# A change to a kernel

A Trainium2 kernel in raw Bass. Each change is traced through the code before it is run; then its result is given, and at the end why.

## The inputs

From the reference program:

~~~python
D_MODEL = 1024
BATCH = 1
SEQ = 128
DEPTH = 1
DEC_BATCH = 1
DEC_SEQ = 256
PAST_LEN = 128
GRID_W = 64
HY_WIDTH = D_MODEL // 4
RG_WIDTH = D_MODEL // 4
HG_WIDTH = D_MODEL // 4
RET_WIDTH = D_MODEL - HY_WIDTH - RG_WIDTH - HG_WIDTH
HY_ORDER = 2
HY_SHORT = 3
HY_EMB = 33
HY_BANDS = (HY_EMB - 1) // 2
HY_FFN = 64
HY_DECAY_TARGET = 1e-2
HY_DECAY_SHORT = 0.3
HY_DECAY_LONG = 1.5
RG_HEADS = 8
RG_HEAD_DIM = RG_WIDTH // RG_HEADS
RG_CONV = 4
RG_C = 8.0
HG_HEADS = 4
HG_DK = HG_WIDTH // HG_HEADS
HG_DV = HG_WIDTH // HG_HEADS
HG_CHUNK = 32
RET_HEADS = 4
RET_DH = RET_WIDTH // RET_HEADS
RET_CHUNK = 64
ROPE_BASE = 10000.0
N_EXPERTS = 16
N_GROUPS = 4
E_PER_GROUP = N_EXPERTS // N_GROUPS
TOP_K = 2
D_EXPERT = 512
N_MOD = 6
EPS = 1e-6
PROJ_SPLITS = ((HY_ORDER + 1) * HY_WIDTH, RG_WIDTH, RG_WIDTH,
               HG_WIDTH, HG_WIDTH, HG_WIDTH, HG_WIDTH, HG_WIDTH,
               RET_WIDTH, RET_WIDTH, RET_WIDTH, RET_WIDTH)
PROJ_WIDTH = sum(PROJ_SPLITS)
~~~

The reference program's inputs, by name, type and shape:

~~~text
x_prompt: float32 [1, 128, 1024]
x_sample: float32 [1, 256, 1024]
state_rglru: float32 [1, 1, 2, 256]
state_hgrn: float32 [1, 1, 2, 4, 64, 64]
state_ret: float32 [1, 1, 2, 4, 64, 64]
c: float32 [1, 1024]
c_ctx: float32 [1024]
norm1: float32 [1, 1024]
norm2: float32 [1, 1024]
norm_final: float32 [1024]
w_ada: float32 [1, 1024, 6144]
b_ada: float32 [1, 6144]
w_in: float32 [1, 1024, 3584]
w_out: float32 [1, 1024, 1024]
hy_conv_w: float32 [1, 3, 768]
hy_conv_b: float32 [1, 768]
hy_w1: float32 [1, 33, 64]
hy_b1: float32 [1, 64]
hy_w2: float32 [1, 64, 64]
hy_b2: float32 [1, 64]
hy_w3: float32 [1, 64, 1024]
hy_d: float32 [1, 2, 256]
rg_conv_w: float32 [1, 4, 256]
rg_conv_b: float32 [1, 256]
rg_wa: float32 [1, 2, 8, 32, 32]
rg_ba: float32 [1, 2, 256]
rg_wx: float32 [1, 2, 8, 32, 32]
rg_bx: float32 [1, 2, 256]
rg_lambda: float32 [1, 2, 256]
hg_lb: float32 [1, 2, 256]
hg_norm: float32 [1, 256]
ret_decay: float32 [1, 2, 4]
w_router: float32 [1024, 16]
router_bias: float32 [16]
w_gate: float32 [1, 16, 1024, 512]
w_up: float32 [1, 16, 1024, 512]
w_down: float32 [1, 16, 512, 1024]
~~~

## The kernel

This version passes the check below. Parts that the changes do not touch are left out, as marked.

~~~python
import math
from contextlib import ExitStack
import numpy as np
import concourse.bass as bass
from concourse import mybir
ALU = mybir.AluOpType
ACT = mybir.ActivationFunctionType
AX = mybir.AxisListType
F32 = mybir.dt.float32
I32 = mybir.dt.int32
U8 = mybir.dt.uint8
F16 = mybir.dt.float16
P = 128
D = 1024
KT = D // P
CTX, LAT = 128, 256
TOK = CTX + LAT
NT = TOK // P
# ... lines 19 to 22 left out
ROWS = 96
# ... lines 24 to 28 left out
HYC = 256
# ... lines 30 to 35 left out
NLEV = len(LEVELS) + 1
# ... lines 37 to 43 left out
def shape_constants():
# ... lines 45 to 55 left out
    put("sel12", np.repeat(np.eye(ADA_CHUNKS), 2, axis=1))
# ... lines 57 to 103 left out
    put("selc", np.repeat(pick, P, axis=1))
# ... lines 105 to 109 left out
    deltas = np.abs(np.linspace(np.log(1e-2) / 1.5, np.log(1e-2) / 0.3, HYC))
# ... lines 111 to 117 left out
    win = np.concatenate(wins, 0).reshape(NT, P, HYC).transpose(1, 0, 2).reshape(P, NT * HYC)
# ... lines 119 to 125 left out
def backbone_step(nc, cols, A, O):
# ... lines 127 to 129 left out
    NS = 3
# ... lines 131 to 134 left out
    with ctx:
# ... lines 136 to 163 left out
        hgn = sb("hgn", [P, HYC])
# ... lines 165 to 183 left out
        RGG = mb("RGG", [P, 2, TOK])
        HQ = mb("HQ", [P, 2 * TOK])
        HX = mb("HX", [P, 2, 2 * TOK])
        HK = mb("HK", [P, 2, 2 * TOK])
        HTOT = mb("HTOT", [P, 2, 6])
        TMH = mb("TMH", [P, NT, 2 * HYC])
        HF = mb("HF", [P, 3, 2, 2, HYC])
        HNY = mb("HNY", [1, 2, 2, HYC])
# ... lines 192 to 212 left out
        W = t_at(1536, 1536).rearrange("p (d n) -> p d n", d=2)
# ... lines 214 to 226 left out
        ZT = t_at(3584, 768).rearrange("p (t n) -> p t n", t=2)
# ... lines 228 to 234 left out
        hf = HF[:, :, :, :, :].rearrange("p u r o c -> p (u r o c)")
        mask_in = hf[:, 0:NLEV * 2 * P]
# ... lines 237 to 254 left out
        G2 = eb("G2", [P, 2, D])
        gw = eb("gw", [P, NT, 2])
        lst = eb("lst", [P, NT * E], I32)
        rows = eb("rows", [P, NT, 2], I32)
# ... lines 259 to 262 left out
        GR = eb("GR", [P, 3, NT * NG])
        PS = eb("PS", [P, NT * NG, 6])
        SEL = eb("SEL", [P, E, P], F16)
        h2tok = [xe[0], xe[1], ye[0]]
        YG = [slot[3 + k][:, :, :].rearrange("p k n -> p (k n)")[:, 0:NT * D].rearrange("p (j n) -> p j n", j=NT)
              for k in range(2)]
        SO = xeTa[:, 0].rearrange("p k n -> p (k n)")[:, 0:2 * NT * P].rearrange("p (i n) -> p i n", i=2 * NT)
        yp = [y[:, 0:2 * PACK].rearrange("p (h c) -> p h c", h=2) for y in ye]
        NF = he[:, :, :].rearrange("p a n -> p (a n)")
        moe.close()
        XR = x_in
        psum = ctx.enter_context(nc.psum_tensor("psum", [P, 8, 512], F32))
        filled = [sem(f"filled{b}") for b in range(8)]
        emptied = [sem(f"emptied{b}") for b in range(8)]
        loaded = [sem(f"loaded{i}") for i in range(2 * NS)]
# ... lines 278 to 284 stand in the diff
            "ho_var", "hq_exp", "ht_filled", "ht_ready", "hy_done", "late_in", "lev_arg", "lev_exp",
            "lev_ready", "kl_zero", "logits_exp", "mod1", "n2_ready", "n2_rstd", "n2_sq", "n2_var", "nf_in", "pads",
            "pool_step", "qd", "res_in", "rg_a", "rg_b", "rg_b2", "rg_r", "rgo", "ro_gexp", "ro_ready",
            "ro_rstd", "ro_var", "rope", "route", "rs_ready", "rtail", "sc_zero", "sel", "sel_used", "siluc",
            "siluc_exp", "sp_abs", "sp_in", "sp_ready", "state_out", "states0", "u_ready", "up_done",
            "vec_in", "x1", "x2", "x_in", "x_rstd", "x_sq", "x_var", "xc_ready", "xe0", "xe1", "xn_ready",
            "xt_filled", "xt_ready", "y_out0", "y_out1", "ya", "yb", "z1")}
        block = ctx.enter_context(nc.Block())
        uses = {}
        def claim(eng, key):
            n = len(uses)
            uses[key] = n
            if n >= 8:
                eng.wait_ge(emptied[n % 8], n // 8)
            return psum[:, n % 8, :]
# ... lines 300 to 307 left out
        def taken(eng, key):
            n = uses[key]
            eng.wait_ge(emptied[n % 8], n // 8 + 1)
# ... lines 311 to 345 left out
        def _(pe):
            mm = nc.tensor.matmul
            tr = nc.tensor.transpose
            pe.wait_ge(s["first_in"], 16)
# ... lines 350 to 363 left out
            def ada_post(n):
                ada_seen.append(n)
                taken(pe, ("ada", n))
                if n // 2 in (2, 5):
                    for c in range(2):
                        o = claim(pe, ("adag", n, c))
                        mm(o[:, :], C("selc")[:, tile(c)], modrow[:, n % 2, :], start=True, stop=False)
                        fill(mm(o[:, :], C("sel12")[0:ADA_CHUNKS, 2 * n:2 * n + 1].to_broadcast([ADA_CHUNKS, P]),
                                bada[:, :], start=False, stop=True), ("adag", n, c))
                else:
                    o = claim(pe, ("adac", n))
                    for q in range(4):
                        mm(o[:, 2 * q:2 * q + 2], modrow[:, n % 2, tile(q)], C("pick"), start=True, stop=False)
                        last = mm(o[:, 2 * q:2 * q + 2], bada[:, tile(q)], C("sel12")[0:ADA_CHUNKS, 2 * n:2 * n + 2],
                                  start=False, stop=True)
                    fill(last, ("adac", n))
            ada(0)
            pe.wait_ge(s["filt_in"], 16 * N_FILT)
# ... lines 382 to 384 left out
            ada_post(0)
# ... lines 386 to 389 left out
            ada_post(1)
# ... lines 391 to 397 left out
            ada_post(2)
            pe.wait_ge(s["const_in"], 16)
            pe.wait_ge(s["fsq_ready"], 1)
            for g, js in enumerate(((0,), (1, 2))):
                o = claim(pe, ("fss", g))
                for q in range(2):
                    for j in js:
                        for d in range(2):
                            last = mm(o[:, q * HYC:q * HYC + HYC], C("ones"), FSQ[q][:, j, d * HYC:d * HYC + HYC],
                                      start=(j == js[0] and d == 0), stop=(j == js[-1] and d == 1))
                fill(last, ("fss", g))
            ada_post(3)
# ... lines 410 to 427 left out
            for g, js in enumerate(((0,), (1, 2))):
                o = claim(pe, ("fn", g))
                for j in js:
                    last = mm(o[0:1, :], C("alt"), FS[:, j, :], start=(j == js[0]), stop=(j == js[-1]))
                fill(last, ("fn", g))
# ... lines 433 to 446 left out
            for kt in range(KT):
                taken(pe, ("xT", kt))
# ... lines 449 to 453 left out
            for lev in range(NLEV):
# ... lines 455 to 474 left out
                if 1 <= lev <= 6:
                    ada_post(3 + lev)
# ... lines 477 to 487 left out
            for d in range(2):
                taken(pe, ("kt", d))
# ... lines 490 to 496 left out
            for par in range(2):
                for d in range(2):
                    taken(pe, ("lev", NLEV - 1, d, par))
                taken(pe, ("lev2", NLEV - 1, par))
            for j in range(NT):
                o = claim(pe, ("ho", j))
                first = True
                if j == 1:
                    for d in range(2):
                        taken(pe, ("hU", d))
# ... lines 507 to 531 left out
            pe.wait_ge(s["bd_ready"], 16 * 16)
# ... lines 533 to 539 left out
            def spectra(n):
                for u in range(3):
                    o = claim(pe, ("V", n, u))
                    for r in range(2):
                        last = dft(o[:, r * HYC:r * HYC + HYC], u, r, lambda j: VT[:, j, :])
                    fill(last, ("V", n, u))
                for u in range(3):
                    taken(pe, ("V", n, u))
# ... lines 548 to 567 left out
            for j in range(NT):
                taken(pe, ("vt", 0, j))
# ... lines 570 to 572 left out
            for j in range(NT):
                taken(pe, ("vt", 1, j))
            spectra(1)
            for i in range(4):
                taken(pe, ("in", 5, i))
# ... lines 578 to 600 left out
            taken(pe, "rkt")
# ... lines 602 to 606 left out
            for par in range(2):
                taken(pe, ("rsc", par))
            for j in range(NT):
                o = claim(pe, ("ro", j))
                first = True
                if j == 1:
                    for h in range(4):
                        taken(pe, ("rsl", h))
# ... lines 615 to 636 left out
            for t in range(2):
                taken(pe, ("hm", t))
            w = [chunk(pe, ("out", n)) for n in range(2)]
            banks = {}
            for j in range(NT):
                for n in range(2):
                    banks[j, n] = claim(pe, ("out", n, j))
                    for kt in range(KT - 2):
                        mm(banks[j, n][:, :], hT[:, kt, tile(j)], w[n][:, kt, :], start=(kt == 0), stop=False)
            turn("rm", RO, "ro_ready", 1)
            for t in range(2):
                taken(pe, ("rm", t))
            for j in range(NT):
                for n in range(2):
                    for kt in (KT - 2, KT - 1):
                        last = mm(banks[j, n][:, :], hT[:, kt, tile(j)], w[n][:, kt, :], start=False, stop=(kt == KT - 1))
# ... lines 653 to 661 stand in the diff
                    last = tr(o[:, tile(j)], h2tok[j][:, tile(kt)], ident)
                fill(last, ("x2T", kt))
            for kt in range(KT):
                taken(pe, ("x2T", kt))
            o = claim(pe, "logits")
            for j in range(NT):
                for kt in range(KT):
                    last = mm(o[:, j * E:j * E + E], hT[:, kt, tile(j)], wr[:, kt, :], start=(kt == 0),
                              stop=(kt == KT - 1))
            fill(last, "logits")
            for j in range(NT):
                for half in range(2):
                    o = claim(pe, ("h2", j, half))
# ... lines 675 to 680 stand in the diff
                for i in range(j + 1):
                    mm(o[:, j * E:j * E + E], C("triu") if i == j else C("ones"), RT[:, 6, i, :],
                       start=(i == 0), stop=(i == j))
            for i in range(NT):
                last = mm(o[:, NT * E:NT * E + E], C("ones"), RT[:, 6, i, :], start=(i == 0), stop=(i == NT - 1))
            fill(last, "places")
            o = claim(pe, "lst")
            for j in range(NT):
                pe.wait_ge(s["sel"], j + 1)
                for e in range(E):
                    last = mm(o[:, e:e + 1], SEL[:, e, :], tokid16[:, j:j + 1], start=(j == 0 and e == 0),
                              stop=(j == NT - 1), skip_group_check=True)
                if j < NT - 1:
                    last.then_inc(s["sel_used"], 1)
# ... lines 695 to 726 left out
            def experts(it, first, last_pair):
                for p in range(2):
# ... lines 729 to 750 left out
                    down(1, w).then_inc(s["down_done"], 1)
# ... lines 752 to 780 left out
            def link(ins):
                count[0] += 1
                ins.then_inc(s[name], 1)
                eng.wait_ge(s[name], count[0])
            return link
        @block.sync
        def _(sp):
# ... lines 788 to 790 left out
            for i, (kind, n) in enumerate(PRE):
# ... lines 792 to 796 left out
                if i == 0:
                    for dst, src in vec_loads[:N_VEC // 2]:
                        sp.dma_start(dst, src, allow_slow_non_contiguous=True).then_inc(s["vec_in"], 16)
# ... lines 800 to 802 left out
                    sp.wait_ge(s["filt_in"], 16 * N_FILT)
                if i == 2:
                    sp.dma_start(const[:, FIRST:], A["const"][:, FIRST:]).then_inc(s["const_in"], 16)
                    sp.dma_start(mask_in, A["masks"]).then_inc(s["mask_in"], 16)
# ... lines 807 to 809 left out
                    sp.dma_start(hgn[:, :], A["hg_norm"].to_broadcast([P, HYC])).then_inc(s["late_in"], 16)
            def load_expert(e, p, k, it, signal=None):
                w = (A["w_gate"], A["w_up"], A["w_down"])[k]
                dst = slot[NS * p + k]
                src = w[0, e] if isinstance(e, int) else w[0, bass.ds(e, 1)].rearrange("o a b -> (o a) b")
                if k == 2:
                    dst = dst[:, :, :].rearrange("p k n -> p (k n)").rearrange("p (k d) -> p k d", d=D)
                    src = src.rearrange("(k p) d -> p k d", p=P)
                else:
                    dst = dst[:, :, :]
                    src = src.rearrange("(k p) f -> p k f", p=P)
                sp.dma_start(dst, src).then_inc(loaded[NS * p + k] if signal is None else signal, 16)
# ... lines 822 to 829 left out
            with sp.Fori(1, E // 2) as it:
                for p in range(2):
                    for k, what in enumerate(("gate_done", "up_done", "down_done")):
                        sp.wait_ge(s[what], 2 * it + p - 1)
                        load_expert(2 * it + p, p, k, it)
            with sp.If(further(sp) > 0):
                sp.wait_ge(s["down_done"], E)
                for k in range(3):
                    load_expert(sp.value_load(further_passes[0:1, 1:2], min_val=0, max_val=E - 1), 0, k, 0, s["o_w"])
                with sp.Fori(1, OVER) as o:
                    sp.wait_ge(s["o_down"], o)
                    e = sp.value_load(further_passes[0:1, bass.ds(o + 1, 1)], min_val=0, max_val=E - 1)
# ... lines 842 to 844 left out
        def _(pool):
# ... lines 846 to 849 left out
            def rstd(kind, dst, src):
                pool.wait_ge(s[kind + "_var"], 1)
                n = src.shape[-1]
                g.tensor_tensor(dst, src, mhalf[:, 0:n], ALU.pow).then_inc(s[kind + "_rstd"], 1)
# ... lines 854 to 861 left out
            pool.wait_ge(s["mask_in"], 16)
            g.tensor_copy(mask[:, :, :, :].rearrange("p l d q -> p (l d q)"), mask_in).then_inc(s["mask_ready"], 1)
# ... lines 864 to 877 left out
            for k, name in enumerate(("rg_wa", "rg_wx")):
                for q in range(4):
                    r = slice(q * 32, q * 32 + 32)
                    for d in range(2):
                        pool.dma_start(BD[r, d, k, :, q * 32:q * 32 + 32],
                                       A[name][0, d].rearrange("(t q) i j -> q i t j", q=4)[q]).then_inc(s["bd_ready"], 16)
            take(pool, ("rg", 1, 1, 1))
            pool.dma_start(XR[:, 0, :], A["x_prompt"][0]).then_inc(s["res_in"], 16)
            pool.dma_start(XR[:, 1:3, :], A["x_sample"][0].rearrange("(j p) d -> p j d", p=P)).then_inc(s["res_in"], 16)
# ... lines 887 to 896 left out
            for j in range(NT):
                for half in range(2):
                    taken(pool, ("h2", j, half))
            for j in range(NT):
                pool.dma_start(A["h2_rows"][tile(j), :], h2tok[j][:, :]).then_inc(s["h2_out"], 16)
            taken(pool, "lst")
            pool.wait_ge(s["h2_out"], 16 * NT)
            for n in range(E):
                if n >= 2:
                    pool.wait_ge(s["xt_filled"], n - 1)
                g.indirect_dma_start(out=xe[n % 2][0:ROWS, :], out_offset=None, in_=A["h2_rows"],
                                     in_offset=bass.IndirectOffsetOnAxis(ap=lst[0:ROWS, n:n + 1], axis=0)
                                     ).then_inc(s[f"xe{n % 2}"], 16)
            with pool.If(further(pool) > 0):
                for o in range(OVER):
                    pool.wait_ge(s["o_lst"], o + 1)
                    pool.wait_ge(s["xt_filled"], E) if o == 0 else pool.wait_ge(s["o_xt"], o)
                    g.indirect_dma_start(out=xe[0][0:ROWS, :], out_offset=None, in_=A["h2_rows"],
                                         in_offset=bass.IndirectOffsetOnAxis(ap=lsto[0:ROWS, o:o + 1], axis=0)
                                         ).then_inc(s["o_xe"], 16)
                pool.wait_ge(s["o_out"], 32 * OVER)
            for p in range(2):
                pool.wait_ge(s[f"y_out{p}"], 32 * E // 2)
# ... lines 920 to 926 stand in the diff
            link = steps(act, "act_step")
            a = nc.scalar.activation
            act.dma_start(const[:, 0:FIRST], A["const"][:, 0:FIRST]).then_inc(s["first_in"], 16)
            for dst, src in vec_loads[N_VEC // 2:]:
                act.dma_start(dst, src, allow_slow_non_contiguous=True).then_inc(s["vec_in"], 16)
            act.dma_start(w1[0:HY_EMB, :], A["hy_w1"][0]).then_inc(s["filt_in"], 16)
            act.dma_start(w2[0:HY_FFN, :], A["hy_w2"][0]).then_inc(s["filt_in"], 16)
            act.dma_start(w3[0:HY_FFN, :], A["hy_w3"][0]).then_inc(s["filt_in"], 16)
            act.dma_start(b12[0:HY_FFN, 0:1], A["hy_b1"].rearrange("b n -> n b"),
                          allow_slow_non_contiguous=True).then_inc(s["filt_in"], 16)
            act.dma_start(b12[0:HY_FFN, 1:2], A["hy_b2"].rearrange("b n -> n b"),
                          allow_slow_non_contiguous=True).then_inc(s["filt_in"], 16)
            act.dma_start(z_t[0:HY_EMB, :], A["z_table"]).then_inc(s["filt_in"], 16)
            act.dma_start(win, A["window"].rearrange("p (j n) -> p j n", j=NT)).then_inc(s["filt_in"], 16)
            taken(act, "vcols")
            a(sige[:, :], VC[:, 0:16], ACT.Exp, scale=-1.0).then_inc(s["siluc_exp"], 1)
            act.wait_ge(s["sp_in"], 1)
            link(a(sptmp[:, 0, :], SC16[:, :], ACT.Abs))
            a(sptmp[:, 1, :], sptmp[:, 0, :], ACT.Exp, scale=-1.0).then_inc(s["sp_abs"], 1)
# ... lines 946 to 949 left out
            def modrow_out(n):
                o = take(act, ("ada", n))
                if n >= 2:
                    take(act, ("adag", n - 2, 1) if (n - 2) // 2 in (2, 5) else ("adac", n - 2))
                give(a(modrow[:, n % 2, :], o[:, :], ACT.Copy), ("ada", n))
            def gate_out(n, dst):
                for c in range(2):
                    o = take(act, ("adag", n, c))
                    give(a(dst[:, c, (n % 2) * CW:(n % 2) * CW + CW], o[:, :], ACT.Copy), ("adag", n, c))
            modrow_out(0)
            act.wait_ge(s["fu_arg"], 1)
            a(fu[1][0:HY_FFN, :], fu[0][0:HY_FFN, :], ACT.Sin).then_inc(s["fu_sin"], 1)
            modrow_out(1)
            act.wait_ge(s["fu_arg"], 2)
            a(fu[1][0:HY_FFN, :], fu[0][0:HY_FFN, :], ACT.Sin).then_inc(s["fu_sin"], 1)
            modrow_out(2)
            modrow_out(3)
            for j in range(NT):
                for q in range(2):
                    taken(act, ("fh", j, q))
# ... lines 970 to 973 left out
            for g in range(2):
                taken(act, ("fss", g))
            a(FRS, FRS, ACT.Sqrt).then_inc(s["frs_sqrt"], 1)
            act.wait_ge(s["mod1"], 1)
            for kt in range(1, KT, 2):
                o = take(act, ("xT", kt))
                for c, r in ((0, slice(0, CTX)), (1, slice(CTX, TOK))):
                    last = a(hT[:, kt, r], o[:, r], ACT.Identity, scale=AB[:, 0, kt, c:c + 1], bias=MC[:, 0, kt, c:c + 1])
                give(last, ("xT", kt))
            for i in range(4):
                o = take(act, ("in", 2, i))
                dst = RGG[:, i, :] if i < 2 else HQ[:, (i - 2) * TOK:(i - 1) * TOK]
                give(a(dst, o[:, 0:TOK], ACT.Copy), ("in", 2, i))
            act.wait_ge(s["fs_ready"], 1)
            for i in range(4):
                o = take(act, ("in", 3, i))
                give(a(LF[:, i // 2, (i % 2) * TOK:(i % 2 + 1) * TOK], o[:, 0:TOK], ACT.Copy), ("in", 3, i))
            for i in range(4):
                taken(act, ("in", 3, i))
            link(a(W, LF, ACT.Abs))
            link(a(W, W, ACT.Exp, scale=-1.0))
            a(W, W, ACT.Ln, bias=1.0).then_inc(s["hg_abs"], 1)
            a(HK[:, :, :], LF, ACT.Exp).then_inc(s["hg_exp"], 1)
            for g in range(2):
                taken(act, ("fn", g))
            for i in (2, 3):
                taken(act, ("in", 2, i))
            a(QL[:, 0, :], HQ[:, :], ACT.Exp, scale=-1.0).then_inc(s["hq_exp"], 1)
            for j in range(NT):
                o = take(act, ("in", 4, j))
                give(a(TMH[:, j, :], o[:, :], ACT.Copy), ("in", 4, j))
            for n in (0, 1):
                for i in range(4):
                    o = take(act, ("in", n, i))
                    a(CU[:, 4 * n + i, SEG_C:SEG_C + CTX], o[:, 0:CTX], ACT.Copy)
                    give(a(CU[:, 4 * n + i, SEG_L:SEG_L + LAT], o[:, CTX:TOK], ACT.Copy), ("in", n, i))
            for lev in range(NLEV):
# ... lines 1011 to 1014 left out
                if 1 <= lev <= 6:
                    modrow_out(3 + lev)
                if lev in (2, 3):
                    gate_out(2 + lev, G1)
# ... lines 1019 to 1024 left out
            a(HGATE, TMH[:, :, HYC:2 * HYC], ACT.Exp, scale=-1.0).then_inc(s["ho_gexp"], 1)
            for j in range(NT):
                o = take(act, ("ho", j))
                give(a(HO[:, j, :], o[:, 0:HYC], ACT.Copy), ("ho", j))
            for i in range(4):
                o = take(act, ("in", 5, i))
                give(a(PR[:, i, :], o[:, 0:TOK], ACT.Copy, scale=1.0 if i < 2 else DH ** -0.5), ("in", 5, i))
            for j in range(NT):
                o = take(act, ("in", 6, j))
                give(a(TMR[:, j, :], o[:, :], ACT.Copy), ("in", 6, j))
            for t in range(2):
                o = take(act, ("hm", t))
                give(a(hT[:, 4 + t, :], o[:, 0:TOK], ACT.Copy), ("hm", t))
            act.wait_ge(s["gelu_arg"], 1)
            for d in range(2):
                for k in range(2):
                    for t in range(2):
                        o = take(act, ("rg", d, k, t))
                        c = 4 * k + 2 * d + t
                        give(a(RI[:, d, k, t, :], o[:, 0:RUN], ACT.Tanh, scale=0.5, bias=halfb[:, c:c + 1]),
                             ("rg", d, k, t))
            def vt_out(n):
                for j in range(NT):
                    o = take(act, ("vt", n, j))
                    give(a(VT[:, j, :], o[:, 0:HYC], ACT.Copy), ("vt", n, j))
            vt_out(0)
            for d in range(2):
                for t in range(2):
                    taken(act, ("rg", d, 0, t))
            for d in range(2):
                for t in range(2):
                    c = lamc[:, 2 * d + t:2 * d + t + 1]
                    a(RA[:, d, t, :], RI[:, d, 0, t, :], ACT.Exp, scale=c, bias=c)
                    last = a(RB[:, d, t, :], RI[:, d, 0, t, :], ACT.Tanh, scale=c, bias=c)
            last.then_inc(s["rg_a"], 1)
            a(HQ[:, :], HQ[:, :], ACT.Tanh, scale=math.sqrt(2.0 / math.pi)).then_inc(s["gelu_t"], 1)
            act.wait_ge(s["rg_b2"], 1)
            a(RB, RB, ACT.Sqrt, scale=-1.0).then_inc(s["rg_b"], 1)
# ... lines 1063 to 1065 left out
            for t in range(2):
                for d in range(2):
                    c = SC16[:, 12 + 2 * d + t:13 + 2 * d + t]
                    a(TAIL[:, d, t, :], cnt[:, 0:P] if d else cnt[:, P - 1::-1], ACT.Exp, scale=c)
                    last = a(EI[:, d, t, :], cnt[:, LAT:0:-1] if d else cnt[:, 1:LAT + 1], ACT.Exp, scale=c)
            last.then_inc(s["ei"], 1)
            for h in range(4):
                f, b = SC16[:, 4 + h:5 + h], SC16[:, 8 + h:9 + h]
                a(DEC[:, h, 0, :], C("dist_f"), ACT.Exp, scale=f)
                a(DTMP[:, h, :], C("dist_b"), ACT.Exp, scale=b)
                a(DEC[:, h, 1, :], C("dist_up"), ACT.Exp, scale=f)
                last = a(DEC[:, h, 2, :], C("dist_lo"), ACT.Exp, scale=b)
            last.then_inc(s["dec"], 1)
            act.wait_ge(s["rtail"], 1)
            a(RGATE, TMR[:, :, HYC:2 * HYC], ACT.Exp, scale=-1.0).then_inc(s["ro_gexp"], 1)
            o = take(act, "rkt")
            give(a(RKT.rearrange("p d t n -> p (d t n)"), o[:, :], ACT.Copy), "rkt")
            taken(act, "rU")
            act.wait_ge(s["rgo"], 1)
            for i, name in enumerate(("new_state_hgrn", "new_state_ret")):
                act.dma_start(O[name][0, 0].rearrange("d (t h) k v -> (h k) d t v", h=2), STO[:, 2 * i:2 * i + 2, :, :]
                              ).then_inc(s["state_out"], 16)
            act.dma_start(O["new_state_rglru"][0, 0].rearrange("d (t p) -> p d t", p=P),
                          RGO[:, :].rearrange("p (d t) -> p d t", d=2), allow_slow_non_contiguous=True).then_inc(s["state_out"], 16)
            for j in range(NT):
                o = take(act, ("ro", j))
                give(a(RO[:, j, :], o[:, 0:HYC], ACT.Copy), ("ro", j))
            for t in range(2):
# ... lines 1094 to 1107 stand in the diff
                    last = a(hT[:, kt, r], o[:, r], ACT.Identity, scale=AB[:, 1, kt, c:c + 1], bias=MC[:, 2, kt, c:c + 1])
                give(last, ("x2T", kt))
            for j in range(NT):
                for half in range(2):
                    o = take(act, ("h2", j, half))
                    give(a(h2tok[j][:, half * 512:half * 512 + 512], o[:, :], ACT.Copy), ("h2", j, half))
# ... lines 1114 to 1119 stand in the diff
                act.dma_start(rows.rearrange("r (h c) -> r h c", h=2)[:, :, 0:PACK], yp[p][0:ROWS, :, :]
                              ).then_inc(signal, 16)
                act.dma_start(rows.rearrange("(g r) (h c) -> r h g c", g=3, h=2)[:, :, :, PACK:CW],
                              yp[p][ROWS:P, :, :].rearrange("r h (g c) -> r h g c", g=3)).then_inc(signal, 16)
            def xt_out(n, p, it, lead):
                act.wait_ge(s["xt_filled"], n + 1)
                if not lead:
                    act.wait_ge(s["up_done"], n - 1)
                a(xeTa[:, p].rearrange("p (b k) n -> p b (k n)", b=2), psum[:, 0:2, 0:KT // 2 * ROWS], ACT.Copy
                  ).then_inc(s["xt_ready"], 1)
            def experts(it, first, last_pair):
                for p in range(2):
                    n = 2 * it + p
                    act.wait_ge(s["gate_done"], n + 1)
                    if not first:
                        act.wait_ge(s["ht_filled"], n - 1)
                    a(he[:, p, 0:PACK], psum[:, 2, 0:PACK], ACT.Exp, scale=-1.0).then_inc(s["g_exp"], 1)
                    if not (last_pair and p == 1):
                        xt_out(n + 1, 1 - p, it + p, first and p == 0)
                    act.wait_ge(s["down_done"], n + 1)
                    if not first:
                        act.wait_ge(s[f"y_out{p}"], 32 * it)
                    a(yp[p][:, 0, :], psum[:, 5, 0:PACK], ACT.Copy).then_inc(s["ya"], 1)
                    act.wait_ge(s["ya"], n + 1)
                    act.wait_ge(s["yb"], n + 1)
                    write_rows(n, p, s[f"y_out{p}"])
            xt_out(0, 0, 0, True)
            experts(0, True, False)
            with act.Fori(1, E // 2 - 1) as it:
                experts(it, False, False)
            experts(E // 2 - 1, False, True)
            with act.If(further(act) > 0):
                with act.Fori(0, OVER) as o:
                    act.wait_ge(s["o_xt"], o + 1)
                    a(xeTa[:, 0].rearrange("p (b k) n -> p b (k n)", b=2), psum[:, 0:2, 0:KT // 2 * ROWS], ACT.Copy
                      ).then_inc(s["o_xtr"], 1)
                    act.wait_ge(s["o_up"], o + 1)
                    a(he[:, 0, 0:PACK], psum[:, 2, 0:PACK], ACT.Exp, scale=-1.0).then_inc(s["o_exp"], 1)
# ... lines 1158 to 1173 stand in the diff
            v = nc.vector
            o = take(dve, "vcols")
            give(v.tensor_copy(VC[:, :], o[:, 0:NV]), "vcols")
            taken(dve, "vcols")
            dve.wait_ge(s["vec_in"], 16 * N_VEC)
            v.tensor_copy(SC16[:, 0:4], VC[:, VROWS["lam"]:VROWS["lam"] + 4]).then_inc(s["sp_in"], 1)
            v.tensor_scalar(halfb[:, :], VC[:, VROWS["rba"]:VROWS["rba"] + 8], 0.5, None, ALU.mult)
            dve.wait_ge(s["siluc_exp"], 1)
            link(v.memset(siluc[:, :, :], 0.0))
            link(v.tensor_scalar(sige[:, :], sige[:, :], 1.0, None, ALU.add))
            link(v.reciprocal(sige[:, :], sige[:, :]))
            v.tensor_tensor(siluc[:, :, 0:2].rearrange("p k c -> p c k"),
                            sige[:, :].rearrange("p (c k) -> p c k", c=2),
                            VC[:, 0:16].rearrange("p (c k) -> p c k", c=2), ALU.mult).then_inc(s["siluc"], 1)
# ... lines 1188 to 1206 left out
            def sine_arg(n):
# ... lines 1208 to 1210 left out
                taken(dve, ("fu", n))
# ... lines 1212 to 1221 left out
            dve.wait_ge(s["filt_in"], 16 * N_FILT)
# ... lines 1223 to 1226 left out
            for j in range(NT):
                for q in range(2):
                    o = take(dve, ("fh", j, q))
                    ins = v.tensor_tensor(FH[:, j, q, :, :], o[:, :].rearrange("p (d c) -> p d c", d=2),
                                          win[:, j, :].unsqueeze(1).to_broadcast([P, 2, HYC]), ALU.mult)
# ... lines 1232 to 1237 left out
            taken(dve, ("adac", 2))
            taken(dve, ("adac", 3))
# ... lines 1240 to 1255 left out
                            FH[:, :, :, 1, :].rearrange("p j o c -> p (j o) c"), ALU.add)
            v.tensor_tensor(FD.rearrange("p j (o c) -> p (j o) c", o=2),
                            FH[:, :, :, 0, :].rearrange("p j o c -> p (j o) c"),
                            FH[:, :, :, 1, :].rearrange("p j o c -> p (j o) c"), ALU.subtract).then_inc(s["fs_ready"], 1)
            modulate("xT", 0, range(0, KT, 2))
            dve.wait_ge(s["frs_sqrt"], 1)
            link(v.reciprocal(FRS, FRS))
            dve.wait_ge(s["mask_ready"], 1)
            for u in range(3):
                for r in range(2):
                    o = take(dve, ("fd", u, r))
                    give(v.tensor_tensor(HF[:, u, r].rearrange("p o c -> p (o c)"), o[:, :], FRS[:, min(u, 1), :],
                                         ALU.mult), ("fd", u, r))
            for g in range(2):
# ... lines 1270 to 1275 stand in the diff
            for d in range(2):
                dst = HX[:, 0, :] if d == 0 else W[:, 1, :]
                for t in range(2):
                    r = slice(t * TOK, t * TOK + TOK)
                    last = v.tensor_tensor_scan(dst[:, r], C("reset"), LF[:, d, r], 0.0, ALU.mult, ALU.add)
            link(last)
            wb = W[:, 1, :].rearrange("p (g n) -> p g n", n=P)
            xb = HX[:, 1, :].rearrange("p (g n) -> p g n", n=P)
            v.tensor_copy(HTOT[:, 0, :], HX[:, 0, :].rearrange("p (g n) -> p g n", n=P)[:, :, P - 1])
            v.tensor_copy(HTOT[:, 1, :], wb[:, :, P - 1])
            v.tensor_copy(xb[:, :, 1:P], wb[:, :, 0:P - 1])
            v.memset(xb[:, :, 0:1], 0.0)
            link(v.tensor_scalar(HK[:, :, :], HK[:, :, :], 1.0, None, ALU.add))
            v.reciprocal(HK[:, :, :], HK[:, :, :])
# ... lines 1290 to 1296 left out
            def conv(dst, src, taps, first, w, b, groups):
                n = PADW - (taps - 1)
                for k in range(taps):
                    for t in groups:
                        i_, o_ = src(t)[:, k:k + n], dst(t)[:, first:first + n]
# ... lines 1302 to 1312 left out
            for i in range(4):
                taken(dve, ("in", 0, i))
# ... lines 1315 to 1340 left out
            for i in range(4):
                taken(dve, ("in", 1, i))
# ... lines 1343 to 1382 left out
            def diagonals(o, dst):
                for half in range(2):
                    r = slice(half * 64, half * 64 + 64)
                    yield r, o[r, :, half * 64:half * 64 + 64], dst[r]
            for d in range(2):
                o = take(dve, ("hU", d))
                oo = o[:, :].rearrange("p (i t n) -> p i t n", i=2, t=2)
                for r, src, dst in diagonals(oo[:, 0], STO[:, d]):
                    v.tensor_copy(dst, src)
# ... lines 1392 to 1399 left out
            def head_norm(name, x, x2, gate, g_src, gain):
                n = x.shape[1] * 4
                for j in range(NT):
                    taken(dve, (name, j))
                link(v.tensor_tensor(x2, x, x, ALU.mult))
                link(v.tensor_reduce(stat[:, 0, 0:n], x2.rearrange("p j (h c) -> p (j h) c", c=64), AX.X, ALU.add))
# ... lines 1406 to 1416 left out
                v.tensor_tensor(x, x, gate, ALU.mult).then_inc(s[name + "_ready"], 1)
            dve.wait_ge(s["late_in"], 48)
            head_norm("ho", HO, HO2, HGATE, TMH[:, :, HYC:2 * HYC], hgn[:, :].unsqueeze(1).to_broadcast([P, NT, HYC]))
# ... lines 1420 to 1423 left out
            for d in range(2):
                for k in range(2):
                    for t in range(2):
                        taken(dve, ("rg", d, k, t))
# ... lines 1428 to 1458 left out
                                              RGG[:, :, a0:a1], ALU.mult, ALU.mult)
            last.then_inc(s["rgo"], 1)
            for n in range(2):
                for u in range(3):
                    o = take(dve, ("V", n, u))
                    m1, m2 = M1[:, u % 2], M2[:, u % 2]
                    if n == 1 and u == 0:
                        dve.wait_ge(filled[uses[("y", 0, 1)] % 8], uses[("y", 0, 1)] // 8 + 1)
                    re, im = HF[:, u, 0, n, :], HF[:, u, 1, n, :]
                    v.tensor_tensor(m1.rearrange("p (r c) -> p r c", r=2), o[:, :].rearrange("p (r c) -> p r c", r=2),
                                    re.unsqueeze(1).to_broadcast([P, 2, HYC]), ALU.mult)
                    last = v.tensor_tensor(m2.rearrange("p (r c) -> p r c", r=2),
                                           o[:, :].rearrange("p (r c) -> p r c", r=2),
                                           im.unsqueeze(1).to_broadcast([P, 2, HYC]), ALU.mult)
# ... lines 1473 to 1480 stand in the diff
                    o = take(dve, ("y", n, t))
                    for a0, a1, b0 in ((0, CTX, SEG_C), (CTX, TOK, SEG_L)):
                        z0 = U[:, t, b0:b0 + a1 - a0] if n == 0 else ZT[:, t, a0:a1]
                        last = v.scalar_tensor_tensor(M1.rearrange("p i n -> p (i n)")[:, t * TOK + a0:t * TOK + a1], z0,
                                                      col("hyd", 2 * n + t), o[:, a0:a1], ALU.mult, ALU.add)
                    give(last, ("y", n, t))
                    taken(dve, ("y", n, t))
                dst = ZT if n == 0 else hT[:, 0:2, :]
                for a0, a1, b0 in ((0, CTX, SEG_C), (CTX, TOK, SEG_L)):
                    last = v.tensor_tensor(dst[:, :, a0:a1], M1.rearrange("p i n -> p (i n)")[:, 0:2 * TOK].rearrange(
                        "p (t n) -> p t n", t=2)[:, :, a0:a1], U[:, 2 + 2 * n:4 + 2 * n, b0:b0 + a1 - a0], ALU.mult)
                last.then_inc(s["z1" if n == 0 else "hy_done"], 1)
            dve.wait_ge(s["hy_done"], 1)
            for i in range(4):
                o = take(dve, ("rope", i))
                give(v.tensor_tensor(PX[:, i, :], o[:, 0:LAT], C("sin"), ALU.mult), ("rope", i))
            for i in range(4):
                taken(dve, ("rope", i))
# ... lines 1499 to 1502 left out
            dve.wait_ge(s["ei"], 1)
# ... lines 1504 to 1509 left out
            dve.wait_ge(s["dec"], 1)
# ... lines 1511 to 1525 left out
            for d in range(2):
                for r, src, dst in diagonals(oo[:, d], STO[:, 2 + d]):
                    last = v.tensor_copy(dst, src)
            give(last, "rU")
            head_norm("ro", RO, RO2, RGATE, TMR[:, :, HYC:2 * HYC], None)
            dve.wait_ge(s["res_in"], 32)
            dve.wait_ge(s["state_out"], 48)
            for j in range(NT):
                for n in range(2):
                    o = take(dve, ("out", n, j))
                    c = slice(n * CW, n * CW + CW)
                    g1 = G1[:, min(j, 1), c]
                    give(v.tensor_tensor(h2tok[j][:, c], o[:, :], g1, ALU.mult), ("out", n, j))
                    taken(dve, ("out", n, j))
                    last = v.tensor_tensor(XR[:, j, c], XR[:, j, c], h2tok[j][:, c], ALU.add)
                last.then_inc(s["x1"], 1)
            def norm(name, outs, gain):
                dve.wait_ge(s[name + "_sq"], 1)
                v.tensor_scalar(stat[:, 0, 0:NT], stat[:, 2, 0:NT], 1.0 / D, EPS, ALU.mult, ALU.add
                                ).then_inc(s[name + "_var"], 1)
                dve.wait_ge(s[name + "_rstd"], 1)
                for j in range(NT):
                    if gain is None:
# ... lines 1549 to 1555 stand in the diff
            norm("n2", [h2tok[j][:, :] for j in range(NT)], None)
            modulate("x2T", 1, range(0, KT, 2))
            R = [RT[:, i] for i in range(12)]
            o = take(dve, "logits")
            mx = stat[:, 0, 0:NT]
            lg = o[:, 0:NT * E].rearrange("p (j e) -> p j e", j=NT)
            def over(a, n):
                return a.unsqueeze(2).to_broadcast([P, a.shape[1], n])
            link(v.tensor_reduce(mx, lg, AX.X, ALU.max))
            give(v.tensor_tensor(R[0], lg, over(mx, E), ALU.subtract), "logits")
            dve.wait_ge(s["logits_exp"], 1)
            link(v.tensor_reduce(mx, R[0], AX.X, ALU.add))
            link(v.reciprocal(mx, mx))
            link(v.tensor_tensor(R[0], R[0], over(mx, E), ALU.mult))
            link(v.tensor_tensor(R[1], R[0], rbias[:, :].unsqueeze(1).to_broadcast([P, NT, E]), ALU.add))
# ... lines 1571 to 1596 left out
            v.tensor_reduce(gw[:, :, 0], R[8], AX.X, ALU.add)
            link(v.tensor_reduce(gw[:, :, 1], R[9], AX.X, ALU.add))
            link(v.tensor_reduce(gm, gw[:, :, :], AX.X, ALU.add))
            link(v.reciprocal(gm, gm))
            link(v.tensor_tensor(gw[:, :, :], gw[:, :, :], over(gm, 2), ALU.mult))
# ... lines 1602 to 1605 left out
            taken(dve, "places")
# ... lines 1607 to 1628 left out
            for k in range(2):
                link(v.tensor_tensor(R[9], R[8], R[3 + k], ALU.mult))
                link(v.tensor_reduce(GR[:, 0, k * NT:k * NT + NT], R[9], AX.X, ALU.add))
                link(v.tensor_copy(rows[:, :, k], GR[:, 0, k * NT:k * NT + NT]))
# ... lines 1633 to 1640 left out
            def experts(it, first):
                for p in range(2):
# ... lines 1643 to 1653 left out
                    if not (first and p == 0):
                        dve.wait_ge(s["down_done"], n)
                    v.tensor_copy(heT[:, :, :].rearrange("p q n -> p (q n)"), psum[:, 4, 0:PACK]).then_inc(s["ht_ready"], 1)
                    dve.wait_ge(s["down_done"], n + 1)
# ... lines 1658 to 1663 left out
            with dve.If(further(dve) > 0):
# ... lines 1665 to 1672 left out
                    last.then_inc(s["o_sel"], 1)
                    dve.wait_ge(s["o_selm"], o + 1)
                    v.tensor_copy(lsto[:, o:o + 1], psum[:, 7, 0:1]).then_inc(s["o_lst"], 1)
                dve.wait_ge(s["y_out0"], 32 * E // 2)
                with dve.Fori(0, OVER) as o:
                    dve.wait_ge(s["o_exp"], o + 1)
                    v.tensor_scalar(he[:, 0, 0:PACK], he[:, 0, 0:PACK], 1.0, None, ALU.add).then_inc(s["o_h1"], 1)
                    dve.wait_ge(s["o_h1"], o + 1)
                    v.reciprocal(he[:, 0, 0:PACK], he[:, 0, 0:PACK]).then_inc(s["o_h2"], 1)
                    dve.wait_ge(s["o_h2"], o + 1)
                    v.tensor_tensor(he[:, 0, 0:PACK], he[:, 0, 0:PACK], psum[:, 2, 0:PACK], ALU.mult).then_inc(s["o_h3"], 1)
                    dve.wait_ge(s["o_h3"], o + 1)
                    v.tensor_tensor(he[:, 0, 0:PACK], he[:, 0, 0:PACK], psum[:, 3, 0:PACK], ALU.mult).then_inc(s["o_h"], 1)
                    dve.wait_ge(s["o_ht"], o + 1)
# ... lines 1687 to 1700 stand in the diff
N_FILT = 7
TURN_HI = 6.28125
TURN_LO = 2 * math.pi - 6.28125
PI_DOWN = 3.1415925
def kernel(**inputs):
    import concourse.bacc as bacc
    from concourse.bass_utils import run_bass_kernel_spmd as run
    nc = bacc.Bacc("TRN2", target_bir_lowering=False, num_devices=1)
    big, cols, z, win, masks = shape_constants()
    arrays, A, O = {}, {}, {}
    skip = ("hg_lb",)
    for name, a in list(inputs.items()) + [("const", big), ("z_table", z), ("window", win), ("masks", masks)]:
        if name in skip:
            continue
        a = np.ascontiguousarray(a)
        arrays[f"in_{name}"] = a
        A[name] = nc.dram_tensor(f"in_{name}", a.shape, mybir.dt.from_np(a.dtype), kind="ExternalInput").ap()
    outs = (("y_prompt", (1, CTX, D)), ("y_sample", (1, LAT, D)), ("new_state_rglru", (1, 1, 2, HYC)),
            ("new_state_hgrn", (1, 1, 2, 4, 64, 64)), ("new_state_ret", (1, 1, 2, 4, 64, 64)))
    for name, shape in outs:
        O[name] = nc.dram_tensor(f"out_{name}", shape, F32, kind="ExternalOutput").ap()
    A["h2_rows"] = nc.dram_tensor("h2_rows", (TOK, D), F32, kind="Internal").ap()
    A["y_rows"] = nc.dram_tensor("y_rows", ((E + OVER) * ROWS, D), F32, kind="Internal").ap()
    backbone_step(nc, cols, A, O)
    r = run(nc, [arrays], core_ids=[0])
    return tuple(r.results[0][f"out_{name}"] for name, _ in outs)
~~~

## The check

Each version is built for the chip and then run in the instruction-level simulator with its race detector on. The run must end, and the outputs must be finite and agree with the reference within bounds. A version can fail by a data race, a semaphore race, a deadlock, NaN or inf, wrong values, a read of memory that it has not written, or a refusal by the build. The simulator fills memory that was never written with NaN and refuses most reads of bytes that still belong to an earlier tile. The race detector takes semaphore waits and drains, with what follows from them, as order. Queue order serves between TensorE's matmuls and transposes, except in the row-tile case below; on another engine it does not order a compute instruction's write after an earlier compute instruction's read, whatever the distance. It also counts as data races, when nothing orders them, two engines on one PSUM bank and 32-partition quadrant, reads included; two matmuls from different row tiles of one tiling mode into one bank and quadrant; and two Pool instructions in which different Q7 cores both read or both write the same 16 partitions, the cores being counted from each operand's start partition. A wait on an engine's compute instruction covers its earlier compute instructions. Most reads of SBUF or PSUM bytes last written under another tensor's name are refused, padding included.

## Change 1, to the kernel above

~~~diff
--- before.py
+++ after.py
@@ -278,7 +278,7 @@
         s = {name: sem(name) for name in (
             "y_zero", "route2", "o_xe", "o_out", "o_lst", "o_sel", "o_selm", "o_step", "o_xt", "o_xtr", "o_w", "o_up", "o_h", "o_ht",
             "o_htr", "o_down", "o_exp", "o_y", "o_h1", "o_h2", "o_h3",
-            "act_step", "bd_ready", "first_in", "const_in", "mask_in", "mask_ready", "dec", "down_done", "dve_step", "ei", "filt_in", "fin_in",
+            "act_step", "bd_ready", "first_in", "const_in", "mask_in", "mask_ready", "dec", "down_done", "dve_step", "ei", "filt_in", "fin_in0", "fin_in1", "fin_in2", "fin_w",
             "fin_out", "fin_ready", "fin_rstd", "fin_sq", "fin_var", "frs_sqrt", "fs_ready", "fsq_ready",
             "fu_arg", "fu_sin", "g_exp", "gate_done", "gelu_arg", "gelu_t", "h1", "h2", "h2_out", "h3",
             "h_ready", "hg_abs", "hg_exp", "hg_qk", "hg_texp", "hg_tx", "ho_gexp", "ho_ready", "ho_rstd",
@@ -653,9 +653,7 @@
                     fill(last, ("out", n, j))
             ada(10)
             ada(11)
-            ada_post(10)
-            ada_post(11)
-            pe.wait_ge(s["n2_ready"], 1)
+            pe.wait_ge(s["n2_ready"], NT)
             for kt in range(KT):
                 o = claim(pe, ("x2T", kt))
                 for j in range(NT):
@@ -675,6 +673,8 @@
                     for q in range(4):
                         last = tr(o[:, tile(q)], hT[:, half * 4 + q, tile(j)], ident)
                     fill(last, ("h2", j, half))
+            ada_post(10)
+            ada_post(11)
             pe.wait_ge(s["route"], 1)
             o = claim(pe, "places")
             for j in range(NT):
@@ -920,7 +920,8 @@
             for j in range(NT):
                 for k in range(2):
                     g.indirect_dma_start(out=YG[k][:, j, :], out_offset=None, in_=A["y_rows"],
-                                         in_offset=bass.IndirectOffsetOnAxis(ap=rows[:, j, k:k + 1], axis=0)).then_inc(s["fin_in"], 16)
+                                         in_offset=bass.IndirectOffsetOnAxis(ap=rows[:, j, k:k + 1], axis=0)
+                                         ).then_inc(s[f"fin_in{j}"], 16)
             rstd("fin", stat[:, 1, 0:NT], stat[:, 0, 0:NT])
         @block.scalar
         def _(act):
@@ -1094,14 +1095,12 @@
                 o = take(act, ("rm", t))
                 give(a(hT[:, 6 + t, :], o[:, 0:TOK], ACT.Copy), ("rm", t))
             act.wait_ge(s["state_out"], 48)
-            modrow_out(10)
-            modrow_out(11)
-            gate_out(10, G2)
-            gate_out(11, G2)
             for j in range(NT):
                 act.wait_ge(s["x1"], j + 1)
                 last = a(h2tok[j][:, :], XR[:, j, :], ACT.Square, accum_out=stat[:, 2, j:j + 1])
             last.then_inc(s["n2_sq"], 1)
+            modrow_out(10)
+            modrow_out(11)
             for kt in range(1, KT, 2):
                 o = take(act, ("x2T", kt))
                 for c, r in ((0, slice(0, CTX)), (1, slice(CTX, TOK))):
@@ -1114,6 +1113,8 @@
                 if j == 0:
                     taken(act, "logits")
                     a(RT[:, 0], RT[:, 0], ACT.Exp).then_inc(s["logits_exp"], 1)
+            gate_out(10, G2)
+            gate_out(11, G2)
             def write_rows(block, p, signal):
                 rows = A["y_rows"][block * ROWS:(block + 1) * ROWS, :] if isinstance(block, int) else \
                     A["y_rows"][bass.ds(block * ROWS, ROWS), :]
@@ -1158,16 +1159,20 @@
                     act.wait_ge(s["o_y"], o + 1)
                     write_rows(o + E, 0, s["o_out"])
                     act.wait_ge(s["o_out"], 32 * o + 32)
+            for j in range(NT):
+                act.wait_ge(s[f"fin_in{j}"], 32)
+                a(YG[0][:, j, :], YG[0][:, j, :], ACT.Copy, scale=gw[:, j, 0:1]).then_inc(s["fin_w"], 1)
             act.dma_start(NF, A["norm_final"].rearrange("(o n) -> o n", o=1).to_broadcast([P, D])
                           ).then_inc(s["nf_in"], 16)
-            act.wait_ge(s["x2"], 1)
-            for j in range(NT):
+            for j in range(NT):
+                act.wait_ge(s["x2"], j + 1)
                 last = a(YG[1][:, j, :], XR[:, j, :], ACT.Square, accum_out=stat[:, 2, j:j + 1])
             last.then_inc(s["fin_sq"], 1)
-            act.wait_ge(s["fin_ready"], 1)
-            act.dma_start(O["y_prompt"][0], XR[:, 0, :]).then_inc(s["fin_out"], 16)
-            act.dma_start(O["y_sample"][0].rearrange("(j p) d -> p j d", p=P), XR[:, 1:3, :]).then_inc(s["fin_out"], 16)
-            act.wait_ge(s["fin_out"], 32)
+            for j in range(NT):
+                dst = O["y_prompt"][0] if j == 0 else O["y_sample"][0, (j - 1) * P:j * P, :]
+                act.wait_ge(s["fin_ready"], j + 1)
+                act.dma_start(dst, XR[:, j, :]).then_inc(s["fin_out"], 16)
+            act.wait_ge(s["fin_out"], 16 * NT)
         @block.vector
         def _(dve):
             link = steps(dve, "dve_step")
@@ -1270,6 +1275,7 @@
                 o = take(dve, ("fn", g))
                 give(v.tensor_tensor(HNY[0:1, g].rearrange("p o c -> p (o c)"), o[0:1, :], FRS[0:1, g, :], ALU.mult),
                      ("fn", g))
+            link(v.memset(HF[0:1, 0:2, 1, :, :], 0.0))
             dve.wait_ge(s["hg_abs"], 1)
             dve.wait_ge(s["hg_exp"], 1)
             link(v.scalar_tensor_tensor(LF, LF, 0.0, W, ALU.min, ALU.subtract))
@@ -1473,8 +1479,7 @@
                     link(last)
                     if u < 2:
                         ny = HNY[0:1, u, n, :]
-                        v.tensor_tensor(m1[0:1, HYC:], o[0:1, HYC:], ny, ALU.mult)
-                        link(v.memset(m2[0:1, :], 0.0))
+                        link(v.tensor_tensor(m1[0:1, HYC:], o[0:1, HYC:], ny, ALU.mult))
                     v.tensor_tensor(Y[:, u, 0, :], m1[:, 0:HYC], m2[:, HYC:], ALU.subtract)
                     give(v.tensor_tensor(Y[:, u, 1, :], m1[:, HYC:], m2[:, 0:HYC], ALU.add), ("V", n, u))
                 for t in range(2):
@@ -1549,7 +1554,7 @@
                         last = v.tensor_scalar(outs[j], XR[:, j, :], stat[:, 1, j:j + 1], None, ALU.mult)
                     else:
                         last = v.scalar_tensor_tensor(outs[j], XR[:, j, :], stat[:, 1, j:j + 1], gain, ALU.mult, ALU.mult)
-                last.then_inc(s[name + "_ready"], 1)
+                    last.then_inc(s[name + "_ready"], 1)
             link(v.scalar_tensor_tensor(AB[:, 1], MC[:, 3], 1.0,
                                         VC[:, VROWS["norm2"]:VROWS["norm2"] + KT].unsqueeze(2).to_broadcast([P, KT, 2]),
                                         ALU.add, ALU.mult))
@@ -1687,14 +1692,12 @@
                     v.tensor_copy(heT[:, :, :].rearrange("p q n -> p (q n)"), psum[:, 4, 0:PACK]).then_inc(s["o_htr"], 1)
                     dve.wait_ge(s["o_down"], o + 1)
                     v.tensor_copy(yp[0], psum[:, 5:7, 0:PACK]).then_inc(s["o_y"], 1)
-            dve.wait_ge(s["fin_in"], 16 * 2 * NT)
-            for j in range(NT):
-                link(v.tensor_scalar(YG[0][:, j, :], YG[0][:, j, :], gw[:, j, 0:1], None, ALU.mult))
+            for j in range(NT):
+                dve.wait_ge(s["fin_w"], j + 1)
                 link(v.scalar_tensor_tensor(YG[0][:, j, :], YG[1][:, j, :], gw[:, j, 1:2], YG[0][:, j, :],
                                             ALU.mult, ALU.add))
                 link(v.tensor_tensor(YG[0][:, j, :], YG[0][:, j, :], G2[:, min(j, 1), :], ALU.mult))
-                last = v.tensor_tensor(XR[:, j, :], XR[:, j, :], YG[0][:, j, :], ALU.add)
-            last.then_inc(s["x2"], 1)
+                v.tensor_tensor(XR[:, j, :], XR[:, j, :], YG[0][:, j, :], ALU.add).then_inc(s["x2"], 1)
             dve.wait_ge(s["nf_in"], 16)
             norm("fin", [XR[:, j, :] for j in range(NT)], NF)
 N_VEC = 17
~~~

### Trace

1. The hunks, in diff order.
 - Semaphores: `fin_in` becomes `fin_in0..2`, and `fin_w` is new, a net gain of three.
 - PE: `ada_post(10)` and `ada_post(11)` move from before x2T to after h2; the n2 wait becomes `NT`.
 - Pool: the gathers into `YG[k][:, j]` increment `fin_in{j}`.
 - ACT: `modrow_out(10/11)` move after the n2 squares, and `gate_out(10/11, G2)` after the h2 copies.
 - ACT tail: three scaled copies of `YG[0]`, per-j waits on `x2`, and three output DMAs.
 - DVE: a new memset of `HF[0:1, 0:2, 1, :, :]`; the `m2[0:1, :]` memset goes and the `m1` fix-up is linked.
 - DVE `norm`: `_ready` is incremented for each j.
 - DVE tail: the gw multiply goes, `fin_w` waits come in, and `x2` is incremented for each j.

2. Semaphore names. Each `fin_in{j}` gets two gathers of 16, so 32, and ACT waits `s[f"fin_in{j}"], 32`. That is the full sum, so no partial completion can satisfy it. The printed name list grows by a net three, which is small against the 256 on the core, of which some are reserved.

3. PE claims, numbering x2T kt 0..7 as 0..7: logits 8, h2 9..14, adag 15..18, places 19, lst 20. Claim 15 needs x2T 7 emptied, 16 needs logits, 17 and 18 need claims 9 and 10, 19 needs 11, and 20 needs 12. ACT empties h2 before `gate_out`, and DVE empties logits without needing adag. ada(10) and ada(11) sit just before x2T, so kt 6 and 7 reuse their banks after `modrow_out`, which ACT issues before its x2T copies. `modrow_out` needs x1, the ada fills and the fills of `("adac", 8)` and `("adac", 9)`, whose PE work is all issued before the n2 wait. Could this form a cycle? The order above gives none.

4. modrow. `modrow_out(10)` takes `("adac", 8)`, since (10-2)//2 = 4, and `modrow_out(11)` takes `("adac", 9)`. `ada_post` still does `taken(pe, ("ada", n))`. The overwrite of `modrow[:, n % 2]` is therefore ordered both ways. The allocations of `bada` and `modrow` are left out.

5. G2. ACT writes it in `gate_out`; DVE reads it after `fin_w >= j + 1`, an ACT instruction later in the queue, and a wait on it covers the earlier ones. That read is ordered.

6. adag banks against the experts. ACT now reads adag banks at the end of routing. PE's first transposes go to `psum[:, 0:2]`; the printed chain to them is h2 taken by pool, lst taken by pool, then the xe0 gather. None of these includes `gate_out`. Banks from 2 on are covered by `xt_ready`, an ACT instruction after `gate_out`. Does adag fall in bank 0 or 1? The total of claims and lines 695 to 726 are left out, so this remains possible and undecided.

7. n2 and fin. `norm` increments three times; PE waits for 3. ACT waits `fin_ready` 1, 2, 3 before each DMA of `XR[:, j, :]`, and DVE meanwhile writes other j. The destinations are y_prompt and two 128-row slices of y_sample. The final wait is 48 for three DMAs.

8. Final combination, j = 0, 1, 2. ACT scales `YG[0][:, j]` by `gw[:, j, 0:1]`, a legal [P, 1] scale. DVE wrote gw before it emptied lst, pool waited for lst before its gathers, and ACT waits on the gathers. DVE reads both YG halves after `fin_w`, which follows the 32 on `fin_in{j}`. The two YG operations are linked, and the XR add raises `x2`. ACT's square overwrites `YG[1][:, j]` after `x2 >= j + 1`, after DVE's linked read. `norm` reads XR after `fin_sq`. All ordered.

9. The spectra. Before, partition 0 had m2 zeroed for u < 2; now `im` is zero there, so m2 = o * 0 = 0 for finite o. `m1[0:1, HYC:]` is rewritten after `link(last)`, then linked, and only then do the Y operations read it. u = 2 keeps its imaginary part, as before. The values agree.

10. Who wrote HF before the memset? `give(v.tensor_tensor(HF[:, u, r]..., o[:, :], FRS...), ("fd", u, r))`, for (0,1) and (1,1) over all partitions, row 0 included. The memset rewrites row 0 of exactly those blocks. DVE instructions between fd (1,1) and the memset: fd (2,0), fd (2,1), fn 0, fn 1. Those carry only `take` waits on PE fills.

11. Does a PE fill bring order back from fd? PE would have to wait on an fd bank being emptied before filling (2,0), (2,1), fn 0 or fn 1. The fd claims are six and the fn claims two: placed together they occupy eight different banks, so no fn claim reuses an fd bank. Lines 410 to 427 are left out. x2-style transposes of x between fd and fn would need fd emptied, while DVE consumes xT before fd, so little room is left there. No `taken(dve, ("fd", ...))` and no link stands between. `link(v.memset(...))` waits for the memset itself, after it was issued, and orders nothing before it.

12. Does the queue order those two writes? The check takes semaphore waits and drains as order and grants queue order to TensorE only. The Trainium skill's VectorE page says the pipeline drain between operations is not a data-visibility fence. Elsewhere this kernel waits before rewriting, as with `link(last)` ahead of the `m1` patch and `link(v.memset(siluc...))`. The HF memset is an overlapping write with no wait on the first writer. The sequential result would be right in value, so the exposure is a race, not wrong numbers.

13. Weighing. The HF overlap lies on straight-line code and is met first on every schedule; the doubt is only whether the detector counts two Vector writes at this distance. The adag read against the transposes in banks 0 and 1 is a second possible race, dependent on unseen lines. Waits, counts and values elsewhere close. The forecast is a data race, most likely at the HF memset.

Verdict before the run: it fails with a data race (chance of passing: 40 in 100).

### Result

The version failed with a data race.

~~~text
RaceCondition: Single-core race (core 0)
WRITE(HF) without proper synchronization with prior op WRITE(HF) which is DVE instruction #73, but this WRITE is only synchronized with DVE instructions through #71.
Prior Instruction I-3708 : DVE TensorTensor wait:S[filled4]>=4 out=[dt.float32@HF_set+512:[[3072, 128], [1, 512]]] in=[dt.float32@psum_set+2048:[[4096, 128], [1, 512]], dt.float32@G1_set:[[2048, 128], [1, 512]]] op=AluOpType.mult  update:S[emptied4]++1
Current Instruction I-3721 : DVE Memset out=[dt.float32@HF_set+512:[[3072, 1], [1024, 2], [1, 512]]] mode=Const constant=0  update:S[dve_step]++1
~~~

## Trying a fix

Steps 10 to 12 found it: #73 is the `("fd", 0, 1)` multiply at `HF_set+512`, and the new Memset I-3721 is ordered only through #71. Waiting for `("fd", 1, 1)` to be emptied covers both imaginary blocks that the memset rewrites.

~~~diff
--- before.py
+++ after.py
@@ -1276,4 +1276,5 @@
                 give(v.tensor_tensor(HNY[0:1, g].rearrange("p o c -> p (o c)"), o[0:1, :], FRS[0:1, g, :], ALU.mult),
                      ("fn", g))
+            taken(dve, ("fd", 1, 1))
             link(v.memset(HF[0:1, 0:2, 1, :, :], 0.0))
             dve.wait_ge(s["hg_abs"], 1)
~~~

The wait names an increment that the Vector queue has already issued, so it cannot deadlock, and it covers the earlier `fd` writes too. No semaphore or count is added, and the existing link orders the memset before the spectra. The remaining risk is step 6: the moved `adag` reads may share bank 0 or 1 with the first expert transposes, if no left-out line waits for them. Chance of passing: 66 in 100.

The patched version passed the check.

The pass confirms that the missing wait before the new memset was the fault; the patched version was not run on a chip. The patch cures it and keeps the whole change: the wait reaches the last Vector write that the memset overlaps, and leaves `fd` (2, 0), (2, 1) and both `fn` multiplies outside it. It gives up only Vector's freedom to start the memset before that write completes. The forecast's doubt over the `adag` banks guessed at left-out lines, and this check raised no race there.

## Why change 1 failed

The deciding rule comes from the check: queue order counts only between TensorE instructions, so two overlapping Vector writes need a semaphore wait or a drain between them. Before the change nothing rewrote these blocks of `HF` between the `fd` multiplies and the spectra: partition 0 was zeroed in `m2` instead, behind `link(last)`, which waited for the write that it replaced.

On a chip, likely no harm: six Vector instructions stand between fd (0,1) and the memset, and the Trainium skill's VectorE page measured that one intervening op removes a stale same-engine read. It does not measure write after write; not run.

The trace in hindsight. The forecast was right, and for the right cause: steps 10 and 12 decided it, and they hold. Step 11 rested on left-out lines for its bank placing; the message's "only synchronized with DVE instructions through #71" settles that nothing there brought order back. Step 6's doubt over `adag` and the transposes in `psum[:, 0:2]` also rested on left-out lines; the patched version keeps those lines and passes, so the check finds no race there, though the bank is not shown. Step 13's doubt whether the detector counts two Vector writes at this distance is settled: it does.

To carry over. When a Vector write, such as a memset, is added over part of a buffer that earlier Vector instructions wrote, find a wait or a drain that covers the last overlapping write before the new one; a `link` around the new write itself orders only what follows.
